# A change to a kernel

A Trainium2 kernel in raw Bass. Each change is traced through the code before it is run; then its result is given, and at the end why.

## The inputs

From the reference program:

~~~python
D_MODEL = 1024
BATCH = 1
SEQ = 128
DEPTH = 2
DEC_BATCH = 1
DEC_SEQ = 512
PAST_LEN = 128
GRID_W = 64
N_EVEN = (DEPTH + 1) // 2
N_ODD = DEPTH // 2
N_MOD = 6
RMS_EPS = 1e-6
ROPE_THETA = 10000.0
NEG_INF = -1e30
Q_BLOCK = 128
CONV_DIM = 512
CONV_W = 3
HEAD_DIM_B = 64
N_HEADS_B = 8
N_KV_B = 2
WINDOW = 128
BAND_BLOCK = 128
EVEN_IN = 3 * CONV_DIM + (N_HEADS_B + 2 * N_KV_B) * HEAD_DIM_B
EVEN_OUT = CONV_DIM + N_HEADS_B * HEAD_DIM_B
N_HEADS_C = 8
Q_LORA = 384
KV_LORA = 256
NOPE_C = 64
ROPE_C = 32
V_DIM_C = 64
MLA_SCALE = (NOPE_C + ROPE_C) ** -0.5
CHUNK = 128
N_GROUPS_D = 4
GROUP_DIM_D = 128
D_D = N_GROUPS_D * GROUP_DIM_D
ODD_IN = Q_LORA + KV_LORA + ROPE_C + 2 * D_D
ODD_OUT = N_HEADS_C * V_DIM_C + D_D
PEER_HEADS = 8
PEER_DK = 256
N_KEYS = 128
N_EXPERTS = N_KEYS * N_KEYS
PEER_TOPK = 16
PEER_BLOCK = 128
kernel_name = "hybrid_diffusion_prefix_step"
~~~

The reference program's inputs, by name, type and shape:

~~~text
x_prompt: float32 [1, 128, 1024]
x_sample: float32 [1, 512, 1024]
cache_attn_k: float32 [1, 1, 128, 2, 64]
cache_attn_v: float32 [1, 1, 128, 2, 64]
cache_mla_ckv: float32 [1, 1, 128, 256]
cache_mla_krope: float32 [1, 1, 128, 32]
c: float32 [1, 1024]
c_ctx: float32 [1024]
w_mod: float32 [2, 1024, 6144]
b_mod: float32 [2, 6144]
g_norm1: float32 [2, 1024]
g_norm2: float32 [2, 1024]
ev_w_in: float32 [1, 1024, 2304]
ev_conv_w: float32 [1, 3, 512]
ev_sink: float32 [1, 8]
ev_w_out: float32 [1, 1024, 1024]
od_w_in: float32 [1, 1024, 1696]
od_g_qnorm: float32 [1, 384]
od_w_uq: float32 [1, 384, 768]
od_g_kvnorm: float32 [1, 256]
od_w_ukv: float32 [1, 256, 1024]
od_g_sgu: float32 [1, 512]
od_w_spatial: float32 [1, 4, 128, 128]
od_b_spatial: float32 [1, 4, 128]
od_w_out: float32 [1, 1024, 1024]
peer_wq: float32 [2, 1024, 2048]
peer_subkeys: float32 [2, 8, 2, 128, 128]
peer_u: float32 [2, 16384, 1024]
peer_v: float32 [2, 16384, 1024]
g_final: float32 [1024]
~~~

## The kernel

This version passes the check below. Parts that the changes do not touch are left out, as marked.

~~~python
import concourse.bass as bass
from concourse import mybir
from contextlib import ExitStack
P = 128
D, KD = 1024, 8
NP_TOK, NL_TOK = 128, 512
T, NT = 640, 5
HALF = 320
NKEY, PICKS = 128, 128
NH = 8
EPS = 1e-6
SCALE_B, SCALE_C = 64.0 ** -0.5, 96.0 ** -0.5
SPLIT = 8
GROUP = 4
NEG = -1.0e30
def plan():
    chunks, products = [], []
    def add(layer, kind, n, made=1, size=1024, together=False):
        first = len(products)
# ... lines 20 to 39 left out
CHUNKS, PRODUCTS = plan()
# ... lines 41 to 44 left out
def build(nc, a):
    F, R, U32, BF = mybir.dt.float32, mybir.dt.float32r, mybir.dt.uint32, mybir.dt.bfloat16
    ALU, ACT, AX = mybir.AluOpType, mybir.ActivationFunctionType, mybir.AxisListType
    ctx = ExitStack()
    with ctx:
# ... lines 50 to 52 left out
        end = [base]
        def at(name, shape, off, dt=F):
            return nc.alloc_sbuf_tensor_at(name, shape, dt, offset=off)
        def sb(name, shape, dt=F):
            size = 4
            for n in shape[1:]:
                size *= n
            if dt == BF:
                size //= 2
            off = end[0]
            end[0] += (size + 31) // 32 * 32
            return at(name, shape, off, dt)
        def sem(name):
            return ctx.enter_context(nc.semaphore(name))
        x = sb("x", [P, KD, T])
        act_at = end[0]
        a_hi = sb("a_hi", [P, KD, T], R)
        a_lo = sb("a_lo", [P, KD, T], R)
        w_hi = sb("w_hi", [P, SPLIT, 1024], R)
        w_in = sb("w_in", [P, SPLIT, 1024])
        w_lo = at("w_lo", [P, SPLIT, 1024], end[0] - SPLIT * 4096, R)
        ident = sb("ident", [P, P])
        ones = sb("ones", [P, P])
        iota = sb("iota", [P, P])
# ... lines 77 to 82 stand in the diff
        g_norm = sb("g_norm", [P, 5, KD])
        gain = sb("gain", [P, 4, KD, 2])
        mod_v = sb("mod_v", [P, 3, 2])
        sink = sb("sink", [P, NH])
        conv_w = sb("conv_w", [P, 4, 3])
        g_small = sb("g_small", [P, 5])
# ... lines 89 to 94 stand in the diff
        picks = at("picks", [P, 3, NT, PICKS], tmp_at)
        a_out_at = end[0]
# ... lines 97 to 103 stand in the diff
        u_pad = at("u_pad", [P, 648], work + 26624)
# ... lines 105 to 122 left out
        ckv_hi = at("ckv_hi", [P, 2, 768], act_at + 15360, R)
        ckv_lo = at("ckv_lo", [P, 2, 768], act_at + 21504, R)
        k_head = at("k_head", [96, 2, 768], act_at + 27648)
        q_head = at("q_head", [96, 2, T], act_at + 33792)
# ... lines 127 to 134 stand in the diff
        cand = at("cand", [P, NH, 16, 16], work + 40960)
# ... lines 136 to 138 left out
        best = at("best", [P, NH, 16], work + 52224)
        place = at("place", [P, NH, 16], work + 52736, U32)
        part_i = at("part_i", [P, NH, 16], work + 53248, U32)
        part_f = at("part_f", [P, NH, 16], work + 53760)
        g_sum = at("g_sum", [P, NH], work + 54272)
        gates = [at(f"gates{i}", [P, NKEY, 32], work + 16384 * i) for i in range(2)]
        one_a = at("one_a", [P, 8, NKEY], work + 32768, BF)
# ... lines 146 to 153 stand in the diff
        const1_in, cache_in, cache1_in = sem("const1_in"), sem("cache_in"), sem("cache1_in")
        raw_in = [sem(f"raw_in{i}") for i in range(SPLIT)]
        hi_done, lo_done, slot_ready = sem("hi_done"), sem("lo_done"), sem("slot_ready")
        made = sem("made")
        taken = [sem(f"taken{i}") for i in range(2)]
        mod_in = [sem(f"mod_in{i}") for i in range(8)]
        mod_b_in = [sem(f"mod_b_in{i}") for i in range(2)]
        x_in, ones_in, c_cols_in, c_ready = sem("x_in"), sem("ones_in"), sem("c_cols_in"), sem("c_ready")
        mod_pe_used = sem("mod_pe_used")
        mod_used, silu_ready = sem("mod_used"), sem("silu_ready")
        mod_v_in = [sem(f"mod_v_in{i}") for i in range(3)]
        mod_v_used, mod_v_sum, c_in = sem("mod_v_used"), sem("mod_v_sum"), sem("c_in")
# ... lines 166 to 176 left out
        lat_norm, lat_hi, lat_lo, kr_ready = sem("lat_norm"), sem("lat_hi"), sem("lat_lo"), sem("kr_ready")
        sc_done, sc_read = sem("sc_done"), sem("sc_read")
        subk_in = sem("subk_in")
        shifted, exp_done, picks_ready = sem("shifted"), sem("exp_done"), sem("picks_ready")
        turned, turned_read = sem("turned"), sem("turned_read")
        hot_ready, hot_used, gate_read = sem("hot_ready"), sem("hot_used"), sem("gate_read")
        gates_out = [sem(f"gates_out{i}") for i in range(2)]
# ... lines 184 to 198 stand in the diff
        WQ = {l: product_at(l, "wq") for l in range(2)}
        UM = {l: product_at(l, "u") for l in range(2)}
# ... lines 201 to 203 left out
        UC = {l: chunk_at(l, "u") for l in range(2)}
        VC = {l: chunk_at(l, "v") for l in range(2)}
        PIECES = 2
        A_EARLY = EARLY * SPLIT // 2
        A_LATE = (NKEY - EARLY * SPLIT) // 4
# ... lines 209 to 215 stand in the diff
        def local(b):
# ... lines 217 to 226 left out
        def wait(eng, s, value):
            if not isinstance(value, int) or value > 0:
                eng.wait_ge(s, value)
        def has_taken(eng, m):
            eng.wait_ge(taken[m % 2], m // 2 + 1)
# ... lines 232 to 239 stand in the diff
            layer, kind, i, size = CHUNKS[n][:4]
# ... lines 241 to 254 left out
        def _(sp):
# ... lines 256 to 269 left out
            for l in range(2):
# ... lines 271 to 281 left out
                with sp.Fori(0, BODIES) as i:
                    for u in range(SPLIT):
                        slot = (UC[l] + u) % SPLIT
                        sp.wait_ge(made, UM[l] - SPLIT + 1 + u + SPLIT * i)
                        sp.dma_start(landing(slot),
                                     a["u"][l, bass.ds(SPLIT * i + u, 1)].rearrange("o p n -> (o p) n"))\
                          .then_inc(raw_in[slot], 16)
                def load_values(c, u):
                    slot = (VC[l] + u) % SPLIT
                    sp.dma_start(landing(slot), a["v"][l, bass.ds(c, 1)].rearrange("o p n -> (o p) n"))\
                      .then_inc(raw_in[slot], 16)
                def load_ag(c, u):
# ... lines 294 to 308 stand in the diff
                    sp.wait_ge(*last_use(VC[l] + u - SPLIT))
                    load_values(u, u)
# ... lines 311 to 323 stand in the diff
                            sp.wait_ge(mod_v_used, u + 1 - 3 + 3 * i)
                            sp.dma_start(w_mod_v[:, u], a["w_mod"][1, bass.ds(u + 3 * i, 1)]
                                         .rearrange("o p n -> (o p) n")).then_inc(mod_v_in[u], 16)
            for k in range(KD):
                sp.wait_ge(y_ready, k + 1)
                sp.dma_start(a["y"][:, k, :], y[:, k, :]).then_inc(y_out, 16)
            sp.wait_ge(y_out, 16 * KD)
            sp.wait_ge(state_out, 16 * 4)
        @block.gpsimd
        def _(pool):
            def low(n, slot, size):
                pool.wait_ge(hi_done, n + 1)
                pool.tensor_tensor(w_lo[:, slot, 0:size], landing(slot, size),
                                   w_hi[:, slot, 0:size].bitcast(F), ALU.subtract).then_inc(lo_done, 1)
            def split_chunk(n):
                slot, size = n % SPLIT, CHUNKS[n][3]
                pool.wait_ge(raw_in[slot], 16 * (n // SPLIT + 1))
                pool.tensor_copy(w_hi[:, slot, 0:size], landing(slot, size)).then_inc(hi_done, 1)
                low(n, slot, size)
            def split_loop(first, start):
                with pool.Fori(start, BODIES) as i:
                    for u in range(SPLIT):
                        n = first + u
                        pool.wait_ge(raw_in[n % SPLIT], 16 * (n // SPLIT + 1) + 16 * i)
# ... lines 348 to 359 stand in the diff
                pe.wait_ge(lo_done, PRODUCTS[m][4] + 1)
# ... lines 361 to 363 left out
            def linear_step(out, w, width, k, kt, hi, lo, n, off=0):
                wh = w_hi[:, w, off + k * width:off + (k + 1) * width]
                wl = w_lo[:, w, off + k * width:off + (k + 1) * width]
# ... lines 367 to 406 left out
            def norm_sum(k, tiles=KD):
                i = norms[0]
                if k == 0 and i:
                    pe.wait_ge(var_ready, i)
                q = SQ[i] + k
                pe.wait_ge(sq_ready, q + 1)
                for h in range(2):
                    mm = pe.matmul(aux[0][:, h, 0:HALF], ones[:], tmp[:, q % 2, h * HALF:(h + 1) * HALF],
                                   start=(k == 0), stop=(k == tiles - 1), skip_group_check=True)
                mm.then_inc(sq_used, 1)
                if k == tiles - 1:
                    norms[0] += 1
# ... lines 419 to 516 left out
            def experts(l):
                def expert(m0, w, split_value, taken_value, beside=0, between=None):
# ... lines 519 to 521 left out
                    for h in range(2):
                        n = slice(h * HALF, (h + 1) * HALF)
                        for k in range(KD):
                            mm = linear_step(acc[m0 % 2][:, h, 0:HALF], w, P, k, KD, a_hi, a_lo, n)
                            if h == 1 and k == KD - 1:
                                mm.then_inc(made, 1)
                            if KD * h + k in spots:
                                between()
                with pe.Fori(0, EARLY) as i:
                    for u in range(SPLIT):
                        expert(UM[l] + u, (UC[l] + u) % SPLIT, UC[l] + u + 1 + SPLIT * i,
                               (UM[l] + u) // 2 + (SPLIT // 2) * i)
# ... lines 534 to 546 stand in the diff
                    for j in range(4):
                        tok = (4 * q + j) % 8
                        for part in range(3):
                            mm = pe.matmul(aux[(q % 4) // 2][:, q % 2, j * P:(j + 1) * P], one_a[:, tok, :],
                                           one_b[:, tok, part, :], start=(part == 0), stop=(part == 2))
                    mm.then_inc(hot_used, 1)
                def late(i):
                    for k in range(2):
# ... lines 555 to 603 stand in the diff
                         weights=lambda t, k: t[:, first:first + 4, k * P:(k + 1) * P])
# ... lines 605 to 696 left out
        def _(act):
# ... lines 698 to 810 left out
            def experts(l):
# ... lines 812 to 821 stand in the diff
                def early(i):
# ... lines 823 to 831 left out
                act.activation(gate_in, gate_in, ACT.Exp).then_inc(exp_done, 1)
# ... lines 833 to 840 stand in the diff
                def store_gates(k, piece, first_token):
                    keys = slice(NKEY // PIECES * piece, NKEY // PIECES * (piece + 1))
                    act.dma_start(a["gate_s"][l, keys, :, bass.ds(first_token, 32)].rearrange("e p t -> p e t"),
                                  gates[k][:, keys, :]).then_inc(gates_out[k], 16)
                def late(i):
                    for k in range(2):
                        q = 0
                        for u in range(SPLIT):
                            c = SPLIT * (EARLY + k) + BRIDGE + u
                            m0 = UM[l] + c
# ... lines 851 to 894 stand in the diff
            root()
# ... lines 896 to 986 left out
        def _(dve):
            steps = [0]
            def note(ins):
                ins.then_inc(dve_step, 1)
                steps[0] += 1
            def settle():
                dve.wait_ge(dve_step, steps[0])
            def step(ins):
                note(ins)
                settle()
# ... lines 997 to 1015 left out
            def add_to_x(k, l, row, banks, free):
                parts = [(slice(0, P), banks[0][:, 0:P], 0), (slice(P, HALF), banks[0][:, P:HALF], 1),
                         (slice(HALF, T), banks[1][:, 0:HALF], 1)]
                for i, (cols, src, c) in enumerate(parts):
                    ins = dve.scalar_tensor_tensor(x[:, k, cols], src, mod[:, l, KD * row + k, c:c + 1],
# ... lines 1021 to 1053 left out
            def gains(n):
                row = (1, 4)[n % 2]
                step(dve.scalar_tensor_tensor(gain[:, n], mod[:, n // 2, KD * row:KD * row + KD, :], 1.0,
                                              g_norm[:, n, :].unsqueeze(2).to_broadcast([P, KD, 2]),
# ... lines 1058 to 1063 stand in the diff
            dve.wait_ge(lo_ready, KD)
            tile = FIRST_MOD
# ... lines 1066 to 1099 left out
            for u in range(NUNIT + 3):
# ... lines 1101 to 1110 left out
                if u < NUNIT:
# ... lines 1112 to 1117 left out
                    if b > 0:
                        note(ins)
                        skip = P * (local(b)[0] - b)
                        ins = dve.scalar_tensor_tensor(s_sb[:, u % 4, P:n], s_bank(u)[:, P:n], SCALE_B,
# ... lines 1122 to 1145 left out
            def top16(heads, values, indices, data):
                for half in range(2):
# ... lines 1148 to 1154 left out
                    if half == 0:
# ... lines 1156 to 1161 stand in the diff
                    top16(16, top_v, top_i, lambda h: scores[:, t, h, :])
                    step(dve.tensor_copy(top_f[:], top_i[:]))
                    side = [v[:].rearrange("p (h s) k -> p h s k", s=2) for v in (top_v, top_f)]
# ... lines 1165 to 1177 left out
                    gate = picks[:, 2, t, :].rearrange("p (h k) -> p h k", h=NH)
                    ins = dve.tensor_tensor(gate, best[:], best[:, :, 0:1].to_broadcast([P, NH, 16]),
# ... lines 1180 to 1184 left out
                every = picks[:, 2, :, :].rearrange("p t (h k) -> p (t h) k", h=NH)
# ... lines 1186 to 1207 stand in the diff
                                one_b[:, tok % 8], iota_b[:].unsqueeze(1).to_broadcast([P, 3, NKEY]),
                                picks_t[:, 1, column], picks_t[:, 2:5, column].to_broadcast([P, 3, NKEY]),
# ... lines 1210 to 1218 stand in the diff
                    dve.tensor_tensor(p_raw[:, k % 2, :], ag[:, k % 4, 0, :], ag[:, k % 4, 1, :], ALU.mult)\
                       .then_inc(p_made, 1)
# ... lines 1221 to 1227 stand in the diff
                    w, c_v = w_mod_v[:, s, :], c_all_v
                    dve.wait_ge(silu_ready, 2)
                    for c in range(2):
                        wait(dve, mod_v_sum, 2 * s + c + 6 * i)
                        dve.tensor_tensor_reduce(out=unread[:], in0=w, in1=c_v[:, c, :], scale=1.0, scalar=0.0,
                                                 op0=ALU.mult, op1=ALU.add, accum_out=mod_v[:, s, c:c + 1])\
                           .then_inc(mod_v_sum, 1)
# ... lines 1235 to 1273 stand in the diff
            route(0)
# ... lines 1275 to 1295 left out
            for n in range(NT):
# ... lines 1297 to 1305 left out
                for src, cols in parts:
                    ins = dve.tensor_tensor(lo[:, k, cols], src, hi[:, k, cols].bitcast(F), ALU.subtract)
# ... lines 1308 to 1349 left out
           "iota": np.tile(np.arange(NKEY, dtype=f), (P, 1))}
# ... lines 1351 to 1376 left out
    def chunks(w, n=None):
# ... lines 1378 to 1400 left out
    rows = [w[512 + 64 * h:576 + 64 * h] for j in range(4) for h in (j, 4 + j)]
# ... lines 1402 to 1441 left out
        args[name] = nc.dram_tensor(name, (2, NKEY, P, T), f32, kind="Internal").ap()
# ... lines 1443 to 1450 left out
~~~

## The check

Each version is built for the chip and then run in the instruction-level simulator with its race detector on. The run must end, and the outputs must be finite and agree with the reference within bounds. A version can fail by a data race, a semaphore race, a deadlock, NaN or inf, wrong values, a read of memory that it has not written, or a refusal by the build. The simulator fills memory that was never written with NaN and refuses most reads of bytes that still belong to an earlier tile.

## Change 1, to the kernel above

~~~diff
--- before.py
+++ after.py
@@ -77,6 +77,7 @@
         iota_b = sb("iota_b", [P, P], BF)
         mask = sb("mask", [P, 384])
         perm = sb("perm", [P, P])
+        rope_at = end[0]
         rope = sb("rope", [P, 2, NL_TOK])
         mod = sb("mod", [P, 2, 48, 2])
         b_mod = sb("b_mod", [P, 2, 48])
@@ -89,6 +90,7 @@
         stat = sb("stat", [P, 4, 8])
         ss = sb("ss", [P, 8])
         c_cols = sb("c_cols", [P, KD, 2])
+        tok = sb("tok", [P, 1])
         tmp_at = end[0]
         tmp = sb("tmp", [P, 2, T])
         rstd = sb("rstd", [P, T])
@@ -97,7 +99,7 @@
         a_out = sb("a_out", [P, 2, T])
         work = end[0]
         room = base + slab_bytes - work
-        assert room >= 54304, room
+        assert room >= 61952, room
         y = at("y", [P, KD, T], work)
         kT = at("kT", [P, 768], work + 20480)
         vt = at("vt", [P, 6, P], work + 23552)
@@ -127,8 +129,8 @@
         c_all = at("c_all", [P, 2, D], work + 36416)
         w_mod = at("w_mod", [P, 8, D], work)
         w_mod_b = at("w_mod_b", [P, 2, D], work + 44608)
-        c_all_v = at("c_all_v", [P, 2, D], work + 37888)
-        w_mod_v = at("w_mod_v", [P, 3, D], work + 25600)
+        c_all_v = at("c_all_v", [P, 2, D], work + 53760)
+        w_mod_v = at("w_mod_v", [P, 3, D], work + 40960)
         unread = at("unread", [P, D], a_out_at)
         scores = at("scores", [P, NT, 16, NKEY], work)
         subk = at("subk", [P, 16, NKEY], work + 40960)
@@ -146,8 +148,18 @@
         one_b = at("one_b", [P, 8, 3, NKEY], work + 34816, BF)
         picks_t = at("picks_t", [P, 5, T], work + 40960)
         part_b = at("part_b", [P, T], work + 32768, BF)
-        ag = at("ag", [P, 4, 2, T], work)
-        p_raw = at("p_raw", [P, 2, T], work + 20480)
+        ag = at("ag", [P, 4, 2, NL_TOK], work)
+        p_raw = at("p_raw", [P, 2, NL_TOK], work + 16384)
+        p_his = at("p_his", [P, SPLIT, NL_TOK], act_at, R)
+        p_los = at("p_los", [P, SPLIT, NL_TOK], act_at + 16384, R)
+        found = at("found", [P, 4, D], work + 20480)
+        total = at("total", [P, D], work + 36864)
+        where = at("where", [P, 2, PICKS], rope_at)
+        where_now = at("where_now", [P, 2, 8], rope_at + 1024, U32)
+        act_now = at("act_now", [P, 8], rope_at + 1088)
+        part_now = at("part_now", [P, 8], rope_at + 1120)
+        act_p = nc.dram_tensor("act_p", (2 * NKEY * P * NP_TOK, 1), F, kind="Internal").ap()
+        act_p_rows = act_p.rearrange("(l c p t) o -> l c p (t o)", l=2, c=NKEY, p=P)
         acc = [ctx.enter_context(nc.psum_tensor(f"acc{i}", [P, 2, 512], F)) for i in range(2)]
         aux = [ctx.enter_context(nc.psum_tensor(f"aux{i}", [P, 2, 512], F)) for i in range(2)]
         const_in = sem("const_in")
@@ -184,15 +196,19 @@
         a_st = [sem(f"a_stored{i}") for i in range(4)]
         ag_in = [sem(f"ag_in{i}") for i in range(4)]
         p_made, p_hi, p_lo = sem("p_made"), sem("p_hi"), sem("p_lo")
-        v_done, v_taken = sem("v_done"), sem("v_taken")
+        v_done, v_taken, v_sum = sem("v_done"), sem("v_taken"), sem("v_sum")
+        hi_v, where_ready = sem("hi_v"), sem("where_ready")
+        found_in = [sem(f"found_in{i}") for i in range(4)]
+        act_in = [sem(f"act_in{i}") for i in range(2)]
+        part_ready, added, total_turned = sem("part_ready"), sem("added"), sem("total_turned")
         y_ready, y_out = sem("y_ready"), sem("y_out")
         block = ctx.enter_context(nc.Block())
         N_CONST, N_CONST1 = 10, 5
         BY_DVE = 10
         FIRST_MOD = 16
-        MOD_BESIDE = {1: 2, **{n: 3 for n in range(8, 12)}, **{n: 2 for n in range(12, 21)}}
+        MOD_BESIDE = {1: 2, **{n: 3 for n in range(6, 10)}, **{n: 2 for n in range(10, 19)}}
         MOD_BEFORE_ROPE, MOD_BEFORE_CONV = 14, (6, 4, 4, 4)
-        EARLY = 5
+        EARLY = 7
         BRIDGE = 1
         BUILT = 2
         OUT = {l: product_at(l, "out") for l in range(2)}
@@ -209,7 +225,11 @@
         A_ALL = (A_EARLY + A_LATE, A_EARLY + A_LATE, A_LATE, A_LATE)
         BODIES = NKEY // SPLIT
         NUNIT = NT * NH
-        FIRST_G = {0: 0, 1: NKEY // GROUP}
+        QUADS = PICKS // 4
+        GROUPS = NL_TOK // GROUP
+        V_BANKS = [(b, h) for b in ("aux1", "aux0", "acc0", "acc1") for h in range(2)]
+        ADDS = [("latent", k) for k in range(4)] + [("prompt", k) for k in range(4)] + \
+               [(side, k) for k in range(4, KD) for side in ("latent", "prompt")]
         SQ = [0, 8, 16, 24, 27, 29, 37]
         MIXED_AT = [3, 5, 7, 9] + [2 * NT * (j + 1) + 4 for j in range(3)]
         UNITS0 = [(j, s, b) for j in range(4) for s in range(2) for b in range(NT)]
@@ -232,8 +252,11 @@
         def last_use(n):
             layer, kind, i, size, first, past = CHUNKS[n]
             if kind == "v":
-                return v_done, 16 * (FIRST_G[layer] + i // GROUP + 1)
+                return v_done, NKEY * layer + i + 1
             return made, past
+        def v_bank(dt):
+            name, h = V_BANKS[dt]
+            return {"aux1": aux[1], "aux0": aux[0], "acc0": acc[0], "acc1": acc[1]}[name][:, h, :]
         def landing(slot, size=1024):
             return w_in[:, slot, 0:size]
         def source(n):
@@ -294,15 +317,15 @@
                     if not (isinstance(c, int) and c < 4):
                         sp.wait_ge(p_made, NKEY * l + c - 3)
                     for w, src in enumerate((a["act_s"], a["gate_s"])):
-                        sp.dma_start(ag[:, u % 4, w], src[l, bass.ds(c, 1)].rearrange("o p n -> (o p) n"))\
+                        sp.dma_start(ag[:, u % 4, w], src[l, bass.ds(c, 1), :, P:T].rearrange("o p n -> (o p) n"))\
                           .then_inc(ag_in[u % 4], 16)
                 for u in range(GROUP):
                     sp.wait_ge(*last_use(VC[l] + u - SPLIT))
                     load_values(u, u)
                 for k in range(2):
-                    sp.wait_ge(gates_out[k], 16 * PIECES * 2 * NT * (l + 1))
+                    sp.wait_ge(gates_out[k], 16 * PIECES * 2 * (NT - 1) * (l + 1))
                 for s in range(2):
-                    sp.wait_ge(a_st[s], 16 * (A_ALL[s] * l + SPLIT // 2))
+                    sp.wait_ge(a_st[s], 32 * (A_ALL[s] * l + SPLIT // 2))
                 for u in range(GROUP):
                     load_ag(u, u)
                 for u in range(GROUP, SPLIT):
@@ -311,13 +334,13 @@
                 for u in range(GROUP, SPLIT):
                     load_ag(u, u)
                 for s in range(4):
-                    sp.wait_ge(a_st[s], 16 * A_ALL[s] * (l + 1))
+                    sp.wait_ge(a_st[s], 32 * A_ALL[s] * (l + 1))
                 if l == 0:
                     for u in range(3):
                         sp.dma_start(w_mod_v[:, u], a["w_mod"][1, u]).then_inc(mod_v_in[u], 16)
                 with sp.Fori(1, BODIES) as i:
                     for u in range(SPLIT):
-                        sp.wait_ge(v_done, 16 * (FIRST_G[l] + u // GROUP - 1) + 32 * i)
+                        sp.wait_ge(v_done, NKEY * l - SPLIT + u + 1 + SPLIT * i)
                         load_values(u + SPLIT * i, u)
                         load_ag(u + SPLIT * i, u)
                         if l == 0 and u < 3:
@@ -348,12 +371,45 @@
                         pool.sem_inc(slot_ready, 1)
                         pool.tensor_copy(w_hi[:, n % SPLIT, :], landing(n % SPLIT)).then_inc(hi_done, 1)
                         low(n + SPLIT * i, n % SPLIT, 1024)
+            rows_of_v = a["v"].rearrange("l c p n -> (l c p) n")
+            def fetch(l, i, u):
+                half, k = u // 4, PICKS * l + u + SPLIT * i
+                if u % 4 == 0:
+                    pool.wait_ge(where_ready, QUADS * l + half + 1 + 2 * i)
+                if not (isinstance(i, int) and l == 0 and u < 4):
+                    pool.wait_ge(added, k - 3)
+                pool.sem_inc(slot_ready, 1)
+                pool.indirect_dma_start(found[:, u % 4, :], None, rows_of_v,
+                                        bass.IndirectOffsetOnAxis(ap=where_now[:, 0, u:u + 1], axis=0))\
+                    .then_inc(found_in[u % 4], 16)
+                if u % 4 == 0 and not (isinstance(i, int) and l == 0):
+                    pool.wait_ge(part_ready, QUADS * l + half - 1 + 2 * i)
+                    pool.sem_inc(slot_ready, 1)
+                pool.indirect_dma_start(act_now[:, u:u + 1], None, act_p,
+                                        bass.IndirectOffsetOnAxis(ap=where_now[:, 1, u:u + 1], axis=0))\
+                    .then_inc(act_in[half], 16)
+            def values_loop(l):
+                def body(i):
+                    for u in range(SPLIT):
+                        slot, n = (VC[l] + u) % SPLIT, NKEY * l + u + SPLIT * i
+                        pool.wait_ge(hi_v, n + 1)
+                        pool.tensor_tensor(w_lo[:, slot, :], landing(slot), w_hi[:, slot, :].bitcast(F),
+                                           ALU.subtract).then_inc(lo_done, 1)
+                        if isinstance(i, int) and u == 0:
+                            for s in range(4):
+                                pool.wait_ge(a_st[s], 32 * A_ALL[s] * (l + 1))
+                        fetch(l, i, u)
+                body(0)
+                with pool.Fori(1, BODIES) as i:
+                    body(i)
             for l in range(2):
                 for n in range(len(CHUNKS)):
                     if CHUNKS[n][0] == l and CHUNKS[n][1] not in ("u", "v"):
                         split_chunk(n)
                 split_loop(UC[l], 0)
-                split_loop(VC[l], 0)
+                for k in range(2):
+                    pool.wait_ge(gates_out[k], 16 * PIECES * 2 * (NT - 1) * (l + 1))
+                values_loop(l)
         @block.tensor
         def _(pe):
             def begin(m):
@@ -534,13 +590,13 @@
                 for c in range(SPLIT * EARLY, SPLIT * EARLY + BRIDGE):
                     expert(UM[l] + c, (UC[l] + c) % SPLIT, UC[l] + c + 1, (UM[l] + c) // 2)
                 pe.wait_ge(picks_ready, l + 1)
-                for n in range(15 * l, 15 * l + 15):
-                    t, w = (n - 15 * l) // 3, n % 3
+                for n in range(12 * l, 12 * l + 12):
+                    t, w = 1 + (n - 12 * l) // 3, n % 3
                     if n >= 4:
                         pe.wait_ge(turned_read, n - 3)
                     pe.transpose(aux[(n % 4) // 2][:, n % 2, 0:P], picks[:, w, t, :], ident[:])\
                       .then_inc(turned, 1)
-                pe.wait_ge(turned_read, 15 * (l + 1))
+                pe.wait_ge(turned_read, 12 * (l + 1))
                 def gates_of_four(n, q):
                     wait(pe, gate_read, n - 3)
                     pe.wait_ge(hot_ready, n + 1)
@@ -555,49 +611,64 @@
                         built = iter(range(16))
                         def next_four():
                             q = next(built)
-                            gates_of_four(160 * l + 16 * k + q + 32 * i, q)
+                            gates_of_four(GROUPS * l + 16 * k + q + 32 * i, q)
                         for u in range(SPLIT):
                             c = SPLIT * (EARLY + k) + BRIDGE + u
                             expert(UM[l] + c, (UC[l] + c) % SPLIT, UC[l] + c + 1 + 2 * SPLIT * i,
                                    (UM[l] + c) // 2 + SPLIT * i, BUILT, next_four)
                 late(0)
-                with pe.Fori(1, NT) as i:
+                with pe.Fori(1, NT - 1) as i:
                     late(i)
                 for c in range(NKEY - SPLIT + BRIDGE, NKEY):
                     expert(UM[l] + c, (UC[l] + c) % SPLIT, UC[l] + c + 1, (UM[l] + c) // 2)
-                for m in (UM[l] + NKEY - 2, UM[l] + NKEY - 1):
-                    has_taken(pe, m)
-                def values(i, first=False, last=False):
-                    for gg in range(2):
-                        g = FIRST_G[l] + 2 * i + gg
-                        if not (first and gg == 0):
-                            pe.wait_ge(p_lo, 4 * g + 4)
-                        pe.wait_ge(lo_done, VC[l] + 4 * (2 * i + gg) + 4)
-                        for o in range(16):
-                            dt, h = o // 2, o % 2
-                            wait(pe, v_taken, 16 * g + o - 3)
-                            out = acc[(o % 4) // 2][:, o % 2, 0:HALF]
-                            n = slice(h * HALF, (h + 1) * HALF)
-                            for c in range(GROUP):
-                                if first and gg == 0 and o == 0:
-                                    pe.wait_ge(p_lo, 4 * g + c + 1)
-                                w = (VC[l] + GROUP * gg + c) % SPLIT
-                                ps = GROUP * gg + c
-                                wh, wl = w_hi[:, w, dt * P:(dt + 1) * P], w_lo[:, w, dt * P:(dt + 1) * P]
-                                pe.matmul(out, wh, a_hi[:, ps, n], start=(c == 0), stop=False)
-                                pe.matmul(out, wh, a_lo[:, ps, n], start=False, stop=False)
-                                mm = pe.matmul(out, wl, a_hi[:, ps, n], start=False, stop=(c == GROUP - 1))
-                            mm.then_inc(v_done, 1)
-                            if last and gg == 1 and o >= 3 and o % 2 == 1:
-                                norm_sum((o - 3) // 2)
+                def value_step(dt, u, start, stop):
+                    w = (VC[l] + u) % SPLIT
+                    wh, wl = w_hi[:, w, dt * P:(dt + 1) * P], w_lo[:, w, dt * P:(dt + 1) * P]
+                    pe.matmul(v_bank(dt), wh, p_his[:, u, :], start=start, stop=False)
+                    pe.matmul(v_bank(dt), wh, p_los[:, u, :], start=False, stop=False)
+                    return pe.matmul(v_bank(dt), wl, p_his[:, u, :], start=False, stop=stop)
+                def chunk_ready(i, u):
+                    pe.wait_ge(p_lo, NKEY * l + u + 1 + SPLIT * i)
+                    pe.wait_ge(lo_done, VC[l] + u + 1 + SPLIT * i)
+                def values(i, first=False, past=SPLIT):
+                    for u in range(past):
+                        chunk_ready(i, u)
+                        for dt in range(KD):
+                            if first and u == 0 and dt == 0:
+                                pe.wait_ge(gate_read, GROUPS * (l + 1))
+                            if first and u == 0 and dt == 4:
+                                for m in (UM[l] + NKEY - 2, UM[l] + NKEY - 1):
+                                    has_taken(pe, m)
+                            mm = value_step(dt, u, first and u == 0, False)
+                        mm.then_inc(v_done, 1)
                 values(0, first=True)
                 with pe.Fori(1, BODIES - 1) as i:
                     values(i)
-                values(BODIES - 1, last=True)
-                norm_sum(KD - 1)
+                values(BODIES - 1, past=GROUP)
+                for u in range(GROUP, SPLIT):
+                    chunk_ready(BODIES - 1, u)
+                for dt in range(KD):
+                    for u in range(GROUP, SPLIT):
+                        mm = value_step(dt, u, False, u == SPLIT - 1)
+                        if dt == KD - 1:
+                            mm.then_inc(v_done, 1)
+                    if dt < KD - 1:
+                        mm.then_inc(v_sum, 1)
+                    if dt == 3:
+                        pe.wait_ge(added, PICKS * (l + 1))
+                        pe.wait_ge(v_taken, 16 * l + 2)
+                        for k in range(KD):
+                            mm = pe.transpose(v_bank(k // 4)[:, k % 4 * P:(k % 4 + 1) * P],
+                                              total[:, k * P:(k + 1) * P], ident[:])
+                        mm.then_inc(total_turned, 1)
+                    if dt in (5, 6):
+                        norm_sum(2 * dt - 10)
+                        norm_sum(2 * dt - 9)
+                for k in range(4, KD):
+                    norm_sum(k)
             out_and_route(0)
             experts(0)
-            pe.wait_ge(v_taken, 16 * FIRST_G[1])
+            pe.wait_ge(v_taken, 16)
             first = chunk_at(1, "dzv") % SPLIT
             for i, tiles in enumerate(((0, 1), (2, 3), (4,))):
                 by_token(DZV + i, tiles, 512, ready=3 * KD if i == 0 else None,
@@ -812,10 +883,12 @@
                 def activation(slot, m0, made_value, stores, taken_value, c):
                     out = a_out[:, slot, :] if slot < 2 else tmp[:, slot - 2, :]
                     act.wait_ge(made, made_value)
-                    wait(act, a_st[slot], 16 * stores)
+                    wait(act, a_st[slot], 32 * stores)
                     act.activation(halves(out), feature(m0), ACT.Gelu_apprx_tanh).then_inc(taken[m0 % 2], 1)
                     act.wait_ge(taken[m0 % 2], taken_value)
-                    act.dma_start(a["act_s"][l, bass.ds(c, 1)].rearrange("o p n -> (o p) n"), out)\
+                    act.dma_start(a["act_s"][l, bass.ds(c, 1), :, P:T].rearrange("o p n -> (o p) n"), out[:, P:T])\
+                       .then_inc(a_st[slot], 16)
+                    act.dma_start(act_p_rows[l, bass.ds(c, 1)].rearrange("o p n -> (o p) n"), out[:, 0:P])\
                        .then_inc(a_st[slot], 16)
                 def late_stores(c):
                     return A_ALL[c % 4] * l + (A_EARLY if c % 4 < 2 else 0) + (c - EARLY * SPLIT) // 4
@@ -833,8 +906,8 @@
                 for c in range(SPLIT * EARLY, SPLIT * EARLY + BRIDGE):
                     m0 = UM[l] + c
                     activation(c % 4, m0, m0 + 1, late_stores(c), m0 // 2 + 1, c)
-                for n in range(15 * l, 15 * l + 15):
-                    t, w = (n - 15 * l) // 3, n % 3
+                for n in range(12 * l, 12 * l + 12):
+                    t, w = 1 + (n - 12 * l) // 3, n % 3
                     act.wait_ge(turned, n + 1)
                     act.activation(picks_t[:, w, t * P:(t + 1) * P], aux[(n % 4) // 2][:, n % 2, 0:P],
                                    ACT.Copy).then_inc(turned_read, 1)
@@ -851,44 +924,59 @@
                             activation(c % 4, m0, m0 + 1 + 16 * i, late_stores(c) + 4 * i,
                                        m0 // 2 + 1 + 8 * i, c + 16 * i)
                             for _ in range(BUILT):
-                                n = 160 * l + 16 * k + q + 32 * i
+                                n = GROUPS * l + 16 * k + q + 32 * i
                                 act.wait_ge(hot_used, n + 1)
                                 half, qq = q // 8, q % 8
                                 if qq == 0:
-                                    wait(act, gates_out[half], 16 * PIECES * (2 * NT * l + k + 2 * i))
+                                    wait(act, gates_out[half], 16 * PIECES * (2 * (NT - 1) * l + k + 2 * i))
                                 act.activation(gates[half][:, :, 4 * qq:4 * qq + 4].rearrange("p e t -> p t e"),
                                                aux[(q % 4) // 2][:, q % 2, :].rearrange("p (t e) -> p t e", t=4),
                                                ACT.Copy).then_inc(gate_read, 1)
                                 q += 1
                                 if q % 8 == 0:
-                                    act.wait_ge(gate_read, 160 * l + 16 * k + q + 32 * i)
+                                    act.wait_ge(gate_read, GROUPS * l + 16 * k + q + 32 * i)
                                     for piece in range(PIECES):
-                                        store_gates(half, piece, 128 * i + 64 * k + 32 * half)
+                                        store_gates(half, piece, P + 128 * i + 64 * k + 32 * half)
                 late(0)
-                with act.Fori(1, NT) as i:
+                with act.Fori(1, NT - 1) as i:
                     late(i)
+                def high_v(i, u):
+                    slot = (VC[l] + u) % SPLIT
+                    act.wait_ge(raw_in[slot], 16 * ((VC[l] + u) // SPLIT + 1) + 16 * i)
+                    act.activation(w_hi[:, slot, :], landing(slot), ACT.Copy).then_inc(hi_v, 1)
+                def high_p(i, u):
+                    n = NKEY * l + u + SPLIT * i
+                    act.wait_ge(p_made, n + 1)
+                    if isinstance(i, int) and i == 0:
+                        act.wait_ge(made, UM[l] + NKEY)
+                    else:
+                        act.wait_ge(v_done, n - SPLIT + 1)
+                    act.activation(p_his[:, u, :], p_raw[:, u % 2, :], ACT.Copy).then_inc(p_hi, 1)
                 for c in range(NKEY - SPLIT + BRIDGE, NKEY):
                     m0 = UM[l] + c
+                    if c == NKEY - 1:
+                        high_p(0, 0)
                     activation(c % 4, m0, m0 + 1, late_stores(c), m0 // 2 + 1, c)
-                def high_p(i, chunks=range(SPLIT)):
-                    for k in chunks:
-                        n = NKEY * l + k + SPLIT * i
-                        act.wait_ge(p_made, n + 1)
-                        if not (isinstance(i, int) and i == 0):
-                            act.wait_ge(v_done, 16 * (FIRST_G[l] + k // GROUP - 1) + 32 * i)
-                        act.activation(a_hi[:, k, :], p_raw[:, k % 2, :], ACT.Copy).then_inc(p_hi, 1)
-                high_p(0, range(GROUP))
+                    if c >= NKEY - 6:
+                        high_v(0, c - NKEY + 6)
+                high_p(0, 1)
                 if l == 0:
                     act.dma_start(c_all_v[:], a["c_all"]).then_inc(c_in, 16)
-                    act.wait_ge(c_in, 32)
-                    act.activation(c_all_v[:], c_all_v[:], ACT.Silu).then_inc(silu_ready, 1)
-                high_p(0, range(GROUP, SPLIT))
+                for u in range(2, SPLIT):
+                    if u >= 6:
+                        high_v(0, u)
+                    high_p(0, u)
+                    if l == 0 and u == 4:
+                        act.wait_ge(c_in, 32)
+                        act.activation(c_all_v[:], c_all_v[:], ACT.Silu).then_inc(silu_ready, 1)
                 with act.Fori(1, BODIES) as i:
-                    high_p(i)
+                    for u in range(SPLIT):
+                        high_v(i, u)
+                        high_p(i, u)
             out_and_route(0)
             experts(0)
             def x_complete(l):
-                return lambda k: act.wait_ge(v_taken, 16 * (FIRST_G[l] + NKEY // GROUP) - 14 + 2 * k)
+                return lambda k: act.wait_ge(v_taken, 16 * l + ADDS.index(("prompt", k)) + 1)
             squares(x, complete=x_complete(0))
             for dst, name in ((perm, "perm1"), (rope, "rope1"), (ws_t, "ws_t"), (b_s, "b_s"), (g_sgu, "g_sgu")):
                 act.dma_start(dst[:], a[name]).then_inc(const1_in, 16)
@@ -1058,6 +1146,8 @@
                                               ALU.add, ALU.mult))
             gains(0)
             step(dve.tensor_copy(iota_b[:], iota[:]))
+            step(dve.tensor_tensor_reduce(out=unread[:, 0:P], in0=ident[:], in1=iota[:], scale=1.0, scalar=0.0,
+                                          op0=ALU.mult, op1=ALU.add, accum_out=tok[:]))
             variance()
             normed(0)
             step(dve.memset(u_pad[:], 0.0))
@@ -1156,6 +1246,9 @@
                         for h in range(heads):
                             note(dve.match_replace(data(h), values[:, h, r], data(h), NEG))
                         settle()
+            def next_where(half, first):
+                dve.tensor_copy(where_now[:, :, 4 * half:4 * half + 4], where[:, :, bass.ds(first, 4)])\
+                   .then_inc(where_ready, 1)
             def route(l):
                 four = [P, NH, 16, 16]
                 for t in range(NT):
@@ -1186,22 +1279,32 @@
                 sums = cand[:].rearrange("p h i j -> p (h i j)")[:, 0:NT * NH]
                 step(dve.tensor_reduce(sums, every, AX.X, ALU.add))
                 step(dve.reciprocal(sums, sums))
+                step(dve.scalar_tensor_tensor(where[:, 0, :], picks[:, 1, 0, :], float(P), picks[:, 0, 0, :],
+                                              ALU.mult, ALU.add))
+                step(dve.tensor_scalar(where[:, 1, :], where[:, 0, :], float(NP_TOK), tok[:, 0:1],
+                                       ALU.mult, ALU.add))
                 dve.tensor_tensor(every, every, sums.unsqueeze(2).to_broadcast([P, NT * NH, 16]), ALU.mult)\
                    .then_inc(picks_ready, 1)
-                dve.wait_ge(turned_read, 15 * (l + 1))
+                if l:
+                    for w, rows in enumerate((NKEY * P, NKEY * P * NP_TOK)):
+                        note(dve.tensor_scalar(where[:, w, :], where[:, w, :], float(l * rows), None, ALU.add))
+                    settle()
+                for half in range(2):
+                    next_where(half, 4 * half)
+                dve.wait_ge(turned_read, 12 * (l + 1))
                 for part in range(2):
-                    step(dve.tensor_copy(part_b[:], picks_t[:, 2 + part, :]))
-                    step(dve.tensor_tensor(picks_t[:, 3 + part, :], picks_t[:, 2 + part, :], part_b[:],
-                                           ALU.subtract))
-                    step(dve.tensor_copy(picks_t[:, 2 + part, :], part_b[:]))
+                    gate, rest = picks_t[:, 2 + part, P:T], picks_t[:, 3 + part, P:T]
+                    step(dve.tensor_copy(part_b[:, P:T], gate))
+                    step(dve.tensor_tensor(rest, gate, part_b[:, P:T], ALU.subtract))
+                    step(dve.tensor_copy(gate, part_b[:, P:T]))
             def experts(l):
                 def one_hots(i):
                     for q in range(32):
-                        n = 160 * l + q + 32 * i
+                        n = GROUPS * l + q + 32 * i
                         wait(dve, hot_used, n - 1)
                         for j in range(4):
                             tok = 4 * q + j
-                            column = bass.ds(P * i + tok, 1)
+                            column = bass.ds(P + P * i + tok, 1)
                             dve.tensor_scalar(one_a[:, tok % 8, :], iota_b[:], picks_t[:, 0, column], None,
                                               ALU.is_equal)
                             ins = dve.scalar_tensor_tensor(
@@ -1210,9 +1313,9 @@
                                 ALU.is_equal, ALU.mult)
                         ins.then_inc(hot_ready, 1)
                 one_hots(0)
-                with dve.Fori(1, NT) as i:
+                with dve.Fori(1, NT - 1) as i:
                     one_hots(i)
-                def form(i, k, first=False):
+                def form(i, k):
                     n = NKEY * l + k + SPLIT * i
                     dve.wait_ge(ag_in[k % 4], 32 * (32 * l + k // 4 + 1) + 64 * i)
                     wait(dve, p_lo, n - 1)
@@ -1221,7 +1324,7 @@
                 def low_p(i, k):
                     n = NKEY * l + k + SPLIT * i
                     dve.wait_ge(p_hi, n + 1)
-                    dve.tensor_tensor(a_lo[:, k, :], p_raw[:, k % 2, :], a_hi[:, k, :].bitcast(F), ALU.subtract)\
+                    dve.tensor_tensor(p_los[:, k, :], p_raw[:, k % 2, :], p_his[:, k, :].bitcast(F), ALU.subtract)\
                        .then_inc(p_lo, 1)
                 def modulate_v(i, s):
                     dve.wait_ge(mod_v_in[s], 16 + 16 * i)
@@ -1235,39 +1338,65 @@
                     dve.wait_ge(mod_v_sum, 2 * s + 2 + 6 * i)
                     dve.tensor_copy(mod[:, 1, bass.ds(3 * i + s, 1), :], mod_v[:, s:s + 1, :])\
                        .then_inc(mod_v_used, 1)
-                def sums(i, last=False):
-                    for gg in range(2):
-                        g = FIRST_G[l] + gg + 2 * i
-                        for o in range(16):
-                            if l == 0 and (gg, o) in ((0, 7), (0, 15), (1, 7)):
-                                modulate_v(i, {(0, 7): 0, (0, 15): 1, (1, 7): 2}[gg, o])
-                            if not (last and gg == 1):
-                                j, later = o // 4, (i if gg == 0 else i + 1)
-                                k = j + (GROUP if gg == 0 else 0)
-                                if o % 4 == 0:
-                                    form(later, k)
-                                if o % 4 == 2:
-                                    low_p(later, k)
-                            dt, h = o // 2, o % 2
-                            bank = acc[(o % 4) // 2][:, o % 2, :]
-                            dve.wait_ge(v_done, o + 1 + 16 * g)
-                            wait(dve, v_taken, 16 * g - 16 + o + 1)
-                            if h == 0:
-                                dve.scalar_tensor_tensor(x[:, dt, 0:P], bank[:, 0:P], mod[:, l, 40 + dt, 0:1],
-                                                         x[:, dt, 0:P], ALU.mult, ALU.add)
-                                cols, src = slice(P, HALF), bank[:, P:HALF]
-                            else:
-                                cols, src = slice(HALF, T), bank[:, 0:HALF]
-                            dve.scalar_tensor_tensor(x[:, dt, cols], src, mod[:, l, 40 + dt, 1:2], x[:, dt, cols],
-                                                     ALU.mult, ALU.add).then_inc(v_taken, 1)
-                for k in range(GROUP):
-                    form(0, k)
-                    low_p(0, k)
-                sums(0)
+                def parts(q, half):
+                    dve.wait_ge(act_in[half], 64 * (QUADS // 2 * l + 1) + (64 * q if half == 0 else 64 * q))
+                    cols = slice(4 * half, 4 * half + 4)
+                    dve.tensor_tensor(part_now[:, cols], act_now[:, cols],
+                                      picks[:, 2, 0, bass.ds(8 * q + 4 * half, 4)], ALU.mult)\
+                       .then_inc(part_ready, 1)
+                    dve.wait_ge(part_ready, QUADS * l + half + 1 + 2 * q)
+                def add_row(q, half, j, first=False):
+                    k = PICKS * l + 4 * half + j + SPLIT * q
+                    u = 4 * half + j
+                    dve.wait_ge(found_in[j], 16 * (QUADS * l + half + 1) + 32 * q)
+                    wait(dve, added, k)
+                    if first:
+                        dve.tensor_scalar(total[:], found[:, j, :], part_now[:, u:u + 1], None, ALU.mult)\
+                           .then_inc(added, 1)
+                    else:
+                        dve.scalar_tensor_tensor(total[:], found[:, j, :], part_now[:, u:u + 1], total[:],
+                                                 ALU.mult, ALU.add).then_inc(added, 1)
+                def chunk(i, u, q=None, half=0, first=False):
+                    form(i, u)
+                    if l == 0 and u in (1, 4, 6):
+                        modulate_v(i, (1, 4, 6).index(u))
+                    if q is not None:
+                        if u % 4 == 0:
+                            parts(q, half)
+                        add_row(q, half, u % 4, first and u % 4 == 0)
+                    low_p(i, u)
+                def body(i, last=False):
+                    for u in range(SPLIT):
+                        half = (u // 4 + 1) % 2
+                        chunk(i, u, i - 1 if half else i, half)
+                        if u % 4 == 3 and not (last and u == 7):
+                            dve.wait_ge(added, PICKS * l + u - 3 + SPLIT * i)
+                            next_where(half, 4 + u - 3 + 8 * i if half else 8 + 8 * i)
+                for u in range(4):
+                    chunk(0, u)
+                for u in range(4, SPLIT):
+                    chunk(0, u, 0, 0, first=True)
+                dve.wait_ge(added, PICKS * l + 4)
+                next_where(0, 8)
                 with dve.Fori(1, BODIES - 1) as i:
-                    sums(i)
-                sums(BODIES - 1, last=True)
-                dve.wait_ge(v_taken, 16 * (FIRST_G[l] + 32))
+                    body(i)
+                body(BODIES - 1, last=True)
+                parts(BODIES - 1, 1)
+                for j in range(4):
+                    add_row(BODIES - 1, 1, j)
+                for n, (side, k) in enumerate(ADDS):
+                    if side == "latent":
+                        if k < KD - 1:
+                            dve.wait_ge(v_sum, (KD - 1) * l + k + 1)
+                        else:
+                            dve.wait_ge(v_done, NKEY * (l + 1))
+                        cols, src, c = slice(P, T), v_bank(k), 1
+                    else:
+                        dve.wait_ge(total_turned, l + 1)
+                        cols, src, c = slice(0, P), v_bank(k // 4)[:, k % 4 * P:(k % 4 + 1) * P], 0
+                    dve.scalar_tensor_tensor(x[:, k, cols], src, mod[:, l, 40 + k, c:c + 1], x[:, k, cols],
+                                             ALU.mult, ALU.add).then_inc(v_taken, 1)
+                dve.wait_ge(v_taken, 16 * (l + 1))
                 if l == 0:
                     dve.wait_ge(mod_v_used, 48)
             out_and_route(0)
~~~

### Trace

1. The diff, hunk by hunk.
 - Layout: `rope_at`, `tok`, the `room` assert raised to 61952; `c_all_v` and `w_mod_v` moved. `ag` and `p_raw` shrink to 512 columns. `p_his` and `p_los` lie over `act_at`. New: `found`, `total`, `where`, `where_now`, `act_now`, `part_now`, DRAM `act_p`.
 - Semaphores: `v_sum`, `hi_v`, `where_ready`, `found_in`, `act_in`, `part_ready`, `added`, `total_turned`. `EARLY` 5 to 7, `MOD_BESIDE` shifted.
 - `last_use` now counts one `v_done` per chunk; `v_bank` names all eight PSUM banks.
 - SP: loads of latent columns only, `a_st` counted in 32s.
 - Pool: `fetch` and `values_loop` replace `split_loop(VC[l], 0)`.
 - PE: transposes 15 to 12 per layer, values accumulate over the layer in eight banks, tail with transposed `total`.
 - ACT: two stores per chunk, `high_v` and `high_p`.
 - DVE: `tok`, `where`, `next_where`, `parts`, `add_row`, new final adds.

2. Space. `x` 20480, `a_hi`/`a_lo` 40960, `w_hi`/`w_in` 65536 make 126976. `ident`, `ones`, `iota` 1536, `iota_b` 256, `mask` 1536, `perm` 512, `rope` 4096 make 134912. `mod` through `c_cols` add 1952, `tok` 32, `tmp` and `rstd` 7680, `a_out` 5120: 149696. With 61952 that is 211648, below the about 208 KiB that the Trainium skill's SBUF page gives as usable. The lines that set `base` and `slab_bytes` are left out. `c_all_v` ends at 53760 + 8192 = 61952, exactly the assert.

3. Do the new overlays hit live data? `found` is bytes 20480 to 36864 and `total` 36864 to 40960, over `gates[1]`, `one_a` and `one_b`. Pool waits `gates_out[k]` for `16 * PIECES * 2 * (NT - 1) * (l + 1)` first, and a store of gates follows `gate_read`, which follows `hot_used`. `picks[:, 2]` sits at 5120 to 7680 past `tmp_at`, which is `rstd`, so the late slots in `tmp` (0 to 5120) spare the gates that `parts` reads. These close.

4. Loop counts with `EARLY` = 7: 56 early chunks, 1 bridge, 4 trips of 16, giving 121; the tail `range(NKEY - SPLIT + BRIDGE, NKEY)` is 121 to 127. `A_EARLY` = 28, `A_LATE` = 18. `GROUPS` = 128 groups of four equals 4 trips of 32. Counts agree.

5. Is the gather ring ordered? Quad 2i + half holds rows 8i + 4half onward. Initial `next_where` calls give `where_ready` = 2, the call after chunk 7 gives 3, bodies 1 to 14 add 28, the last adds 1: 32 = `QUADS`. At i = 1, u = 0 `fetch` waits 3. Its `added` wait is k - 3 = 5, and DVE chunk (1, 0) adds row 4, the fifth. DVE there needs `found` of row 4, fetched at (0, 4). At i = 15, u = 7, Pool needs `added` 124 and DVE chunk (15, 7) adds row 123. No cycle appears. `act_in[half]` gets 4 × 16 = 64 per quad, and the next gathers wait `part_ready`, so only whole totals are awaited.

6. Are the indices right? One-hot A takes `picks` 0 as partition and B takes `picks` 1 as column e, and `gate_s` is keyed by e. Row = `picks` 1 × 128 + `picks` 0 matches `(l c p)`. The `act_p` offset adds `tok`, the partition number from `ident` times `iota`; the largest is below 2^22, exact in fp32. The U32 copy then holds the right row.

7. PSUM tail. Values start with `first and u == 0` once per bank over all 512 columns and stop at the last chunk. `v_done` gets 15 × 8 + 4 + 4 = 128 per layer, `v_sum` gets 7. The transposes into dt 0 and 1 (aux1) wait `v_taken` 16l + 2, and `norm_sum` in aux0 follows squares that wait ("prompt", 0), index 4, after latent 0 to 3. The banks are free when reused.

8. Which counters lose increments? The removed call is `split_loop(VC[l], 0)`. Its body did `pool.tensor_copy(w_hi[...]).then_inc(hi_done, 1)` and `low(...)`, once for each of the 128 value chunks. The new `values_loop` does not copy; ACT does, with `.then_inc(hi_v, 1)`, and Pool waits `hi_v` at `NKEY * l + u + SPLIT * i + 1`. So `hi_v` replaces `hi_done` for the values, and `hi_done` gets no increment for them.

9. Who still counts `hi_done` over all chunks? `low` is unchanged: `pool.wait_ge(hi_done, n + 1)`, called from `split_chunk(n)` with n the index into `CHUNKS`. Does that index still include value chunks? The skip `CHUNKS[n][1] not in ("u", "v")` shows they are entries, and `VC[l]` is their first index. `plan` is partly left out, yet the order is fixed by printed counts: Pool works layer 0's chunks, then U, then V, then layer 1, and PE waits `lo_done` at `VC[l] + u + 1 + SPLIT * i` on that one counter. `raw_in` is awaited by the same index. Layer 1 therefore stands after layer 0's 128 value entries.

10. Run the numbers. Layer 0: for n below `VC[0]`, each copy brings `hi_done` to n + 1, and `low` passes. Values: `hi_done` stays at `VC[0]`, `lo_done` rises by 128. Layer 1's first chunk is n = `VC[0]` + 128. Pool copies it and `hi_done` becomes `VC[0]` + 1. `low` then waits for `VC[0]` + 129. Could another engine supply the rest? Before the change Pool alone incremented once per chunk, exactly what n + 1 needs; the diff adds no `hi_done` increment elsewhere. The later Pool copies stand behind this wait on the same queue.

11. Consequence: `lo_done` never reaches layer 1's first chunk, so the PE wait `pe.wait_ge(lo_done, PRODUCTS[m][4] + 1)` stays unmet, and ACT, DVE and SP stop behind it. The 128 short increments are a deterministic loss, not a timing matter.

12. Weighing: the overlays, the gather ring and the PSUM tail close on printed waits, so layer 0 is expected to run through. The missing `hi_done` increments stop Pool at layer 1's first weight split on every schedule. The forecast is a hang.

Verdict before the run: it deadlocks (chance of passing: 5 in 100).

### Result

The version deadlocked.

~~~text
DeadlockException: Deadlock detected!
simulate(): machine quiescent with 5 timeline(s) still parked — deadlock:
  Core 0: DVE waits for SP, SP waits for DVE.
  The program has branches, so an instruction said to be still to come may never run.
  Core 0: DVE is stuck at I-24739 (EventSemaphore, just before kernel.py:1335): mod_v_in0 (Sem135) is 0 and must be >= 16. SP I-433 (DMACopy, kernel.py:340) would add 16, but comes 6 instructions after I-424, where SP is stuck; 1 more instruction would add to it.
  Core 0: SP is stuck at I-424 (DMACopy, kernel.py:320): p_made (Sem194) is 2 and must be >= 3. DVE I-24749 (TensorTensor, kernel.py:1322) would add 1, but comes 8 instructions after I-24739, where DVE is stuck; 45 more instructions would add to it.
  Core 0: ACT is stuck at I-17967 (EventSemaphore, just before kernel.py:954): p_made (Sem194) is 2 and must be >= 3. DVE I-24749 (TensorTensor, kernel.py:1322) would add 1, but comes 8 instructions after I-24739, where DVE is stuck; 45 more instructions would add to it.
  Core 0: PE is stuck at I-8448 (EventSemaphore, just before kernel.py:627): p_lo (Sem196) is 1 and must be >= 2. DVE I-24746 (TensorTensor, kernel.py:1327) would add 1, but comes 6 instructions after I-24739, where DVE is stuck; 46 more instructions would add to it.
  Core 0: PL is stuck at I-1357 (EventSemaphore, just before kernel.py:382): added (Sem209) is 0 and must be >= 1. DVE I-24772 (TensorScalarPtr, kernel.py:1354) would add 1, but comes 23 instructions after I-24739, where DVE is stuck; 47 more instructions would add to it.
~~~

## Trying a fix

DVE waits for `mod_v_in0` in `modulate_v(0, 0)`, which the change put in chunk 1, after two `form` calls; `p_made` is 2. SP reaches the first `w_mod_v` load only after `load_ag(6, 6)` and `load_ag(7, 7)`, which need `p_made` 3 and 4. Moving that load alone would not help: `silu_ready` 2 comes after `high_p(0, 4)`, which needs `p_made` 5. The load must also stay behind the `a_st` waits, since `unread` lies over `a_out`. So the first product must follow `form(0, 4)`. Slots (4, 5, 6) supply that. The second fault, from steps 8 to 10, is separate: `hi_done` lacks 128 increments when layer 1 reaches `low`. Pool can count each value chunk once `hi_v` confirms its copy, without mixing ACT's early copies into U's count.

~~~diff
--- before.py
+++ after.py
@@ -394,4 +394,5 @@
                         slot, n = (VC[l] + u) % SPLIT, NKEY * l + u + SPLIT * i
                         pool.wait_ge(hi_v, n + 1)
+                        pool.sem_inc(hi_done, 1)
                         pool.tensor_tensor(w_lo[:, slot, :], landing(slot), w_hi[:, slot, :].bitcast(F),
                                            ALU.subtract).then_inc(lo_done, 1)
@@ -1359,6 +1360,6 @@
                 def chunk(i, u, q=None, half=0, first=False):
                     form(i, u)
-                    if l == 0 and u in (1, 4, 6):
-                        modulate_v(i, (1, 4, 6).index(u))
+                    if l == 0 and u in (4, 5, 6):
+                        modulate_v(i, (4, 5, 6).index(u))
                     if q is not None:
                         if u % 4 == 0:
~~~

At chunk 4 `p_made` is 5, so SP can finish `load_ag(7, 7)` and ACT can reach Silu. Each body still makes three products in the order 0, 1, 2, so `mod_v_used` ends at 48. `hi_done` again equals the chunk index plus one at layer 1's first `low`. The new increments follow a wait that counted all of U's copies. The remaining risk is a race or wrong value in the gather path or the PSUM tail, which the hang hid. Chance of passing: 66 in 100.

The patched version passed the check.

The run confirms that the two hunks together pass; neither was tested alone, and the patched version was not run on a chip. The patch cures the hang and keeps the change; the first two modulation products of each trip now stand at chunks 4 and 5 instead of 1 and 4. "So the first product must follow `form(0, 4)`" holds only while Silu stays after `high_p(0, 4)`. The count could instead be mended in `low`, by a wait lower by `NKEY` in layer 1.

## Why change 1 failed

The rule comes from the code: a semaphore wait must not need an increment that stands behind it in the same circle of queues.

Before the change, four `form(0, k)` ran ahead of `sums(0)`, and the first `modulate_v` stood at o = 7, behind two more. ACT reached Silu after `high_p(0, range(GROUP))`, which those four forms fed.

A chip would hang too: the Trainium skill's page on debugging hangs names unsatisfiable semaphore waits as a cause.

The trace in hindsight. The forecast was right, by a wrong cause: the run stopped in layer 0's first value trip, before the missing `hi_done` increments mattered.

Step 12 is false: "layer 0 is expected to run through". Step 5 counted the gather ring correctly but never followed `modulate_v` inside `chunk`.

The fault of steps 8 to 10 is real by the printed code, but no run showed it, since no run left it in with the first hang gone. The patched version does not have it, because Pool raises `hi_done` once per value chunk. Step 2 rested partly on left-out lines; the build got past that assert.

To carry over. When a wait on a load is moved to an earlier place in its queue, count what the loading queue must itself await before it issues that load, and check that those increments stand ahead of the moved wait.
